# A change to a kernel

A Trainium2 kernel in raw Bass. Each change is traced through the code before it is run; then its result is given, and at the end why.

## The inputs

From the reference program:

~~~python
D_MODEL = 1024
BATCH = 1
SEQ = 256
DEPTH = 1
HEAD_DIM = 64
FOX_HEADS = 4
MLA_HEADS = 6
DIL_HEADS = 6
MLA_Q_RANK = 384
MLA_KV_RANK = 256
MLA_NOPE_DIM = 64
MLA_ROPE_DIM = 32
MLA_QK_DIM = MLA_NOPE_DIM + MLA_ROPE_DIM
MLA_V_DIM = 64
ROT_DIM = HEAD_DIM // 4
ROPE_THETA = 500000.0
DILATED_PATTERNS = ((128, 1), (512, 4), (2048, 16))
Q_BLOCK = 128
FOX_WIDTH = FOX_HEADS * HEAD_DIM
MLA_WIDTH = MLA_HEADS * MLA_V_DIM
DIL_WIDTH = DIL_HEADS * HEAD_DIM
MIX_WIDTH = FOX_WIDTH + MLA_WIDTH + DIL_WIDTH
MEM_TOKENS = 256
MEM_HEADS = 4
MEM_WIDTH = MEM_HEADS * HEAD_DIM
N_EXPERTS = 32
TOP_K = 4
D_EXPERT = 1024
SWIGLU_ALPHA = 1.702
SWIGLU_LIMIT = 7.0
MOE_CHUNK = 512
RMS_EPS = 1e-6
IN_SPLIT_SIZES = (FOX_WIDTH, FOX_WIDTH, FOX_WIDTH, FOX_HEADS,
                  MLA_Q_RANK, MLA_KV_RANK, MLA_ROPE_DIM,
                  DIL_WIDTH, DIL_WIDTH, DIL_WIDTH)
IN_SPLIT_POINTS = tuple(int(v) for v in np.cumsum(IN_SPLIT_SIZES)[:-1])
~~~

The reference program's inputs, by name, type and shape:

~~~text
x: float32 [1, 256, 1024]
mem: float32 [1, 256, 1024]
positions: int32 [1, 256]
g_mix: float32 [1, 1024]
w_in: float32 [1, 1024, 2596]
b_forget: float32 [1, 4]
g_qa: float32 [1, 64]
g_ka: float32 [1, 64]
g_cq: float32 [1, 384]
g_ckv: float32 [1, 256]
w_uq: float32 [1, 384, 576]
w_ukv: float32 [1, 256, 768]
g_qb: float32 [1, 96]
g_kb: float32 [1, 96]
g_qc: float32 [1, 64]
g_kc: float32 [1, 64]
g_group: float32 [1, 1024]
w_out: float32 [1, 1024, 1024]
g_xmem: float32 [1, 1024]
g_mem: float32 [1, 1024]
w_mq: float32 [1, 1024, 256]
w_mkv: float32 [1, 1024, 512]
g_qm: float32 [1, 64]
g_km: float32 [1, 64]
w_mo: float32 [1, 256, 1024]
g_ffn: float32 [1, 1024]
w_router: float32 [1, 1024, 32]
b_router: float32 [1, 32]
w_e1: float32 [1, 32, 1024, 2048]
b_e1: float32 [1, 32, 2048]
w_e2: float32 [1, 32, 1024, 1024]
b_e2: float32 [1, 32, 1024]
~~~

## The kernel

This version passes the check below. Parts that the changes do not touch are left out, as marked.

~~~python
import itertools
import math
import numpy as np
import concourse.bass as bass
from concourse import mybir
F32 = mybir.dt.float32
I32 = mybir.dt.int32
ALU = mybir.AluOpType
ACT = mybir.ActivationFunctionType
AX = mybir.AxisListType
P = 128
D = 1024
T = 256
NT = T // P
KC = D // P
# ... lines 16 to 24 left out
E = 32
F = 1024
SLOTS = 64
MAX_ROUNDS = T // SLOTS
STEPS = E * MAX_ROUNDS
# ... lines 30 to 36 left out
    _at += _w
IN_W = _at
CHUNKS = {"cq": ("cq", "cq", 65536), "ckv": ("ckv", "kr", 77824), "qk": ("qa", "ka", 0), "vf": ("va", "fa", 16384),
          "qc": ("qc", "qc", 24704), "kc": ("kc", "kc", 36992), "vc": ("vc", "vc", 49280)}
CHUNKS = {n: (COL[a][0], COL[b][1], at) for n, (a, b, at) in CHUNKS.items()}
UNIT_NAMES = [f"{k}{h}" for k, n in (("f", FOX_H), ("m", MLA_H), ("d", DIL_H)) for h in range(n)]
U_OF = {n: u for u, n in enumerate(UNIT_NAMES)}
W1_ROWS, W2_ROWS = 2, 4
W1_UNITS, W2_UNITS = KC // W1_ROWS, F // P // W2_ROWS
UNIT = 2 * F * W1_ROWS
RING = 10
# ... lines 48 to 54 stand in the diff
          w_mo, g_ffn, w_router, b_router, w_e1, b_e1, w_e2, b_e2, out):
    base = 16512
    def at(name, shape, off, dt=F32):
        return nc.alloc_sbuf_tensor_at(name, shape, dt, offset=base + off)
    ring = [at(f"ring{k}", [P, UNIT], 16384 * a) for k, a in enumerate((0, 1, 2, 3, 6, 7, 8, 9, 4, 5))]
    win = {n: at(f"w_in_{n}", [P, KC, b - a], o) for n, (a, b, o) in CHUNKS.items()}
    cqT = at("cq_T", [P, 3, T], 61568)
    ckvT = at("ckv_T", [P, 2, T], 96256)
    wmkv = at("w_mkv_sb", [P, KC, 512], 0)
    wout = at("w_out_sb", [P, KC, D], 16384)
    mlaT = at("mla_T", [P, 2, MLA_H, T], 65536)
    dilT = at("dil_T", [P, 2, 3, T], 77824)
# ... lines 67 to 72 left out
    gain1 = at("gain_mix", [P, D], 126560)
    foxT = at("fox_T", [P, 2, 2, T], 126560)
    wukv = at("w_ukv_sb", [P, 2, MLA_H * 128], 131072)
    memx = at("mem_sb", [P, NT, D], 131072)
    wmq = at("w_mq_sb", [P, KC, 256], 131072)
    wuq = at("w_uq_sb", [P, 3, MLA_H * QK], 139264)
    rtmp = at("rope_tmp", [P, 2, 2, MLA_H, ROPE], 139264)
    b1s = at("b1_rows", [2 * E, F], 139264)
    wmo = at("w_mo_sb", [P, 2, D], 139264)
    rope = at("rope_tab", [P, 8, NT, 16], 146176)
    gain0 = at("gains", [P, D], 147456)
    KVm = at("mem_kv", [P, NT, 512], 151552)
    memT = at("mem_kT", [P, 2, T], 155648)
    foxNB = at("fox_bias", [P, FOX_H, 384], 157696)
    qsq = at("mem_q_squares", [P, 2, T], 157696)
    qmT = at("mem_qT", [P, 2, T], 159744)
    omT = at("mem_oT", [P, 2, T], 161792)
    junk_x2 = at("squares_row", [P, D], 157696)
    Z = 163840
    X = at("x_sb", [P, NT, D], Z)
    H = at("h_sb", [P, NT, D], Z + 8192)
    b1T = at("b1_T", [P, E, 16], Z + 16384)
    hot = at("hot_slot", [P, NT, SLOTS], Z + 18432)
    hotg = at("hot_gate", [P, NT, P], Z + 18944)
    hotT = at("hot_gate_T", [P, T], Z + 19968)
    slot_of = at("slot_table", [P, NT, STEPS + 8], Z + 20992)
    gate_of = at("gate_table", [P, NT, STEPS + 8], Z + 22080)
    iota = at("iota", [P, P], Z + 23168)
    pick = at("picked", [P, 3, NT], Z + 23680)
    more = at("more_steps", [P, 2], Z + 23712, I32)
    more_i, more_groups = more[:, 0:1], more[:, 1:2]
    ident = at("ident", [P, P], Z + 23744)
    U = at("upper", [P, 3, P], Z + 24256)
    stat = at("stat", [P, 448], Z + 25792)
    gcol = at("gain_columns", [P, 2, KC], Z + 27584)
    gk = at("mem_gains", [P, HD], Z + 27648)
    qstat = at("mem_stat", [P, 8, NT * MEM_H], Z + 27904)
    router_w = at("w_router_sb", [P, KC, E], Z + 28160)
    late_smalls = at("late_gains", [P, 160], Z + 29184)
# ... lines 112 to 114 left out
                  ("b_forget", b_forget)]
    small_at = 0
    for n_, a_ in small_list:
        w_ = a_.shape[-1]
        SG[n_] = late_smalls[:, small_at:small_at + w_] if small_at < 160 else smalls[:, small_at - 160:small_at - 160 + w_]
        small_at += w_
    O = Z + 29824
    hT = at("h_T", [P, KC, T], O)
    SCR = at("scratch", [P, 2560], O + 8192)
    Sb, Pb, PTb = (SCR[:, 768 * k:768 * k + 768].rearrange("p (b n) -> p b n", b=2) for k in range(3))
    Pm = at("mem_probs", [P, NT, 4 * T], O + 8192)
    junk_x1 = Pm[:, 1, :]
    rt = at("route", [P, 8, NT, 36], O + 8192)
    rt_gateT = at("gate_T", [E, T], O + 10496)
    b2s = at("b2_sb", [E, D], O + 12288)
    Hs = at("hidden", [P, F], O)
    xgT = at("xg_T", [P, KC // 2, 2, SLOTS], O + 4096)
    xg = at("xg_rows", [P, D // 2], O + 6144)
    glu = at("glu", [P, KC // 2, 2, SLOTS], O + 8192)
    lin = at("lin", [P, KC // 2, 2, SLOTS], O + 10240)
    sig = at("sig", [P, KC // 2, 2, SLOTS], O + 12288)
    actT = at("act_T", [P, KC // 2, 2, SLOTS], O + 14336)
    Ys = at("y_sb", [P, D // 2], O + 16384)
    PS = nc.alloc_psum_tensor("banks", [P, 8, 512], F32)
    sems = {}
    def S(name):
        if name not in sems:
            sems[name] = nc.alloc_semaphore(name)
        return sems[name]
    V, G, A, TE = nc.vector, nc.gpsimd, nc.scalar, nc.tensor
    REQ = {"x": 2, "latents": 4, "fox": 16, "mla": 24, "mem": 2, "dil": 24, "mem_k": 8, "groups": 4, "group_d": 2,
           "x1_0": 1, "x1_1": 1, "x2_0": 1, "x2_1": 1}
    NREQ = sum(REQ.values())
    REQ_AT = dict(zip(REQ, itertools.accumulate(REQ.values(), initial=0)))
    REQ_NO = {n: k for k, n in enumerate(REQ)}
    def cols_of(kind, name):
# ... lines 151 to 181 left out
    def row_cols(q):
        a = P * W1_ROWS * (q // W1_ROWS) + q % W1_ROWS
        return slice(a, a + W1_ROWS * (P - 1) + 1, W1_ROWS)
    def hidden_cols(q, par):
        a = 2 * (P * W2_ROWS * (q // W2_ROWS) + q % W2_ROWS) + par
        return slice(a, a + 2 * W2_ROWS * (P - 1) + 1, 2 * W2_ROWS)
    class Banks:
        def __init__(self, first):
            self.first, self.n = first, 0
        def next(self):
            self.n += 1
            return PS[:, self.first + (self.n - 1) % 4, :]
    made, turned_no, left_no = {}, {}, {}
    def bank_of(name):
        return PS[:, 4 + (made[name] - 1) % 4, :]
# ... lines 197 to 201 left out
    def _(pe):
        product, turn = Banks(4), Banks(0)
# ... lines 204 to 210 left out
            if release is None:
                left_no[name] = len(left_no) + 1
                release = [("mm_out", left_no[name])]
            held[slot] = release
            return bank
        def turn_blocks(name, blocks, rows=P):
            bank = turn.next()
            turned_no[name] = turn.n
            if turn.n > 4:
                pe.wait_ge(S("turned_out"), turn.n - 4)
# ... lines 221 to 226 stand in the diff
        def multiply(name, lhs, rhs, n):
            bank = into(name)
            for c in range(n):
                l, r = lhs(c), rhs(c)
                ins = TE.matmul(bank[:, 0:r.shape[-1]], l, r, start=(c == 0), stop=(c == n - 1))
            ins.then_inc(S("mm_done"), 1)
        def rows(t):
            return lambda c: hT[:, c, t * P:(t + 1) * P]
        def project(n, t):
            if t == 0:
                pe.wait_ge(S(f"w_in_{n}_in"), 16)
            multiply(f"{n}{t}", rows(t), lambda c: win[n][:, c, :], KC)
        def score(name):
# ... lines 240 to 243 left out
            TE.matmul(bank[:, 0:cols - 256], q[:, 0:P], k[:, 0:cols - 256], start=True, stop=True)
            TE.matmul(bank[:, cols - 256:cols], q[:, P:2 * P], k[:, 0:256], start=True,
# ... lines 246 to 251 left out
        def value(name):
            u = U_OF[name]
            v = ATT[u][2]
            pe.wait_ge(S("turned_out"), turned_no["p_" + name])
            bank = into("value_" + name)
            for t, n_, at_ in ((0, 1, 0), (1, 2, 1)):
                for c in range(n_):
                    a = P * (at_ + c)
                    ins = TE.matmul(bank[:, HD * t:HD * t + HD], PTb[:, u % 2, a:a + P], v[c],
                                    start=(c == 0), stop=(c == n_ - 1))
            ins.then_inc(S("mm_done"), 1)
        def memory(name, t, a):
            multiply(f"{name}{t}", rows(t), lambda c: wmkv[:, c, a:a + 256], KC)
# ... lines 265 to 271 left out
        for t in range(NT):
            pe.wait_ge(S("turned_out"), turned_no[f"x{t}1"])
# ... lines 274 to 284 left out
        pe.wait_ge(S("turned_out"), turned_no["ckv"])
# ... lines 286 to 303 left out
        TE.matmul(bank[:, 0:4], U[:, 0, :], logf[:, 0, :], start=True, stop=True)
        TE.matmul(bank[:, 4:8], U[:, 2, :], logf[:, 0, :], start=True, stop=False)
        TE.matmul(bank[:, 4:8], U[:, 0, :], logf[:, 1, :], start=False, stop=True).then_inc(S("mm_done"), 1)
        for h in range(FOX_H):
            bank = into(f"bias{h}")
            TE.matmul(bank[:, 0:P], logfb[:, 0, h, :], U[:, 0, :], start=True, stop=True)
            TE.matmul(bank[:, P:2 * P], logfb[:, 0, h, :], U[:, 2, :], start=True, stop=False)
            TE.matmul(bank[:, P:2 * P], logfb[:, 1, h, :], U[:, 0, :], start=False,
                      stop=True).then_inc(S("mm_done"), 1)
        pe.wait_ge(S("turned_out"), turned_no["fox1"])
# ... lines 314 to 331 left out
        pe.wait_ge(S("turned_out"), turned_no["mla12"])
# ... lines 333 to 349 left out
        pe.wait_ge(S("turned_out"), turned_no["mem01"])
# ... lines 351 to 354 left out
        pe.wait_ge(S("turned_out"), turned_no["mem11"])
# ... lines 356 to 363 left out
        q0 = COL["qc"][0]
        for w in range(2):
            turn_blocks(f"dil{w}a", [proj[:, t, q0 + 384 * w + P * j:q0 + 384 * w + P * j + P] for j in range(2)
                                     for t in range(NT)])
            turn_blocks(f"dil{w}b", [proj[:, t, q0 + 384 * w + 2 * P:q0 + 384 * w + 3 * P] for t in range(NT)])
        value("m5")
        pe.wait_ge(S("turned_out"), turned_no["dil1b"])
        score("d0")
        score("d1")
        memory("mem_v", 1, 256)
# ... lines 374 to 379 stand in the diff
            turn_blocks(f"h{t}b", [H[:, t, 4 * P:5 * P]])
        value("d0")
        value("d1")
        pe.wait_ge(S("w_out_in"), 16)
        pe.wait_ge(S("turned_out"), turned_no["h1b"])
        merge("wo", 0, 0, range(5))
        score("d3")
        turn_p("d2")
        merge("wo", 0, 1, range(5))
        value("d2")
# ... lines 390 to 398 left out
        bank = turn.next()
        turned_no["b1"] = turn.n
        pe.wait_ge(S("turned_out"), turn.n - 4)
        for k in range(8):
            ins = TE.transpose(bank[:, 64 * k:64 * k + 64], b1s[:, hidden_cols(k // 2, k % 2)], ident[0:64, 0:64])
# ... lines 404 to 409 left out
        for t in range(NT):
            turn_blocks(f"hd{t}", [H[:, t, P * c:P * c + P] for c in range(5, KC)])
        def out_d(t, half):
            pe.wait_ge(S("turned_out"), turned_no[f"hd{t}"])
            merge("wd", t, half, range(5, KC))
        def turn_x_half(name, added_name, t, half):
            pe.wait_ge(S("mm_out"), left_no[f"{added_name}{t}{half}"])
            turn_blocks(f"{name}{t}{half}", [X[:, t, P * c:P * c + P] for c in range(4 * half, 4 * half + 4)])
# ... lines 418 to 420 left out
        def queries(t):
            bank = into(f"q{t}", [("q_left", t + 1)])
            for j in range(2):
                for c in range(KC):
                    if j == 0 and c % 4 == 0:
                        pe.wait_ge(S("turned_out"), turned_no[f"x1_{t}{c // 4}"])
                    ins = TE.matmul(bank[:, P * j:P * j + P], wmq[:, c, P * j:P * j + P], hT[:, c, t * P:(t + 1) * P],
                                    start=(c == 0), stop=(c == KC - 1))
            ins.then_inc(S("mm_done"), 1)
        def query_sums(t):
            pe.wait_ge(S("q_squared"), t + 1)
            bank = into(f"ss{t}")
            for j in range(2):
                ins = TE.matmul(bank[:, j:4:2], qsq[:, j, t * P:(t + 1) * P], halves, start=True, stop=True)
            ins.then_inc(S("mm_done"), 1)
        def mem_scores(t):
            pe.wait_ge(S("q_left"), t + 1)
            banks = [into(f"s{par}{t}", [("mem_exped", 4 * t + 2 * par + 2)]) for par in range(2)]
            for j in range(2):
                for par in range(2):
                    r = 64 * par
                    ins = TE.matmul(banks[par][:, T * j:T * j + T], qmT[r:r + 64, j, t * P:(t + 1) * P],
# ... lines 443 to 449 left out
        def mem_values(t):
            pe.wait_ge(S("turned_out"), turned_no[f"pm{t}1"])
            bank = into(f"o{t}", [("o_left", t + 1)])
            for j in range(2):
                for c in range(2):
                    for par in range(2):
                        a = 256 + 64 * (2 * j + par)
                        b = 512 * par + 256 * j + P * c
                        ins = TE.matmul(bank[64 * par:64 * par + 64, P * j:P * j + P], KVm[:, c, a:a + 64],
# ... lines 459 to 465 left out
        def route(t, half):
            if half == 0:
                into(f"router{t}")
            pe.wait_ge(S("turned_out"), turned_no[f"x2_{t}{half}"])
            for c in range(4 * half, 4 * half + 4):
                ins = TE.matmul(bank_of(f"router{t}")[:, 0:E], hT[:, c, t * P:(t + 1) * P], router_w[:, c, :],
                                start=(c == 0), stop=(c == KC - 1))
            if half == 1:
                ins.then_inc(S("mm_done"), 1)
        out_d(0, 0)
        out_d(0, 1)
        out_d(1, 0)
        turn_x("x1_", "wd", 0)
        out_d(1, 1)
        pe.wait_ge(S("w_mq_scaled"), 1)
        queries(0)
        turn_x("x1_", "wd", 1)
# ... lines 483 to 488 stand in the diff
        pe.wait_ge(S("w_mo_in"), 16)
# ... lines 490 to 495 stand in the diff
        pe.wait_ge(S("router_scaled"), 1)
        turn_x_half("x2_", "mo", 1, 0)
        route(0, 0)
        turn_x_half("x2_", "mo", 1, 1)
        route(0, 1)
# ... lines 501 to 506 stand in the diff
        TE.matmul(bank[:, E:2 * E], U[:, 2, :], mask[:, 0, 0:E], start=True, stop=False)
        pe.wait_ge(S("mask_ready"), 2)
        TE.matmul(bank[:, E:2 * E], U[:, 1, :], mask[:, 1, 0:E], start=False, stop=True).then_inc(S("mm_done"), 1)
        bank = into("count", [("counted", 1)])
        assert product.n % 4 == 1
        TE.matmul(bank[:, 0:E], U[:, 2, :], mask[:, 0, 0:E], start=True, stop=False)
        TE.matmul(bank[:, 0:E], U[:, 2, :], mask[:, 1, 0:E], start=False, stop=True).then_inc(S("mm_done"), 1)
        def turn_gates():
            pe.wait_ge(S("gate_ready"), 1)
            for t in range(NT):
                ins = TE.transpose(PS[0:E, B_HID, P * t:P * t + P], rt[:, 6, t, 0:E], ident[:])
            ins.then_inc(S("gates_turned"), 1)
        def gather(i):
            pe.wait_ge(S("hot_made"), i + 1)
            if not (isinstance(i, int) and i == 0):
                pe.wait_ge(S("xgT_out"), i)
            for t in range(NT):
                for h in range(2):
                    ins = TE.matmul(PS[SLOTS * h:SLOTS * h + SLOTS, B_GATHER, :], hot[:, t, :],
                                    H[:, t, 512 * h:512 * h + 512], start=(t == 0), stop=(t == NT - 1))
            ins.then_inc(S("gathered"), 1)
        def turn_gathered(i):
            pe.wait_ge(S("xg_out"), i + 1)
            for q in range(KC // 2):
                ins = TE.transpose(PS[:, B_GATHER, P * q:P * q + P], xg[:, row_cols(q)], ident[:])
            ins.then_inc(S("xg_turned"), 1)
        def turn_hot(i):
            pe.wait_ge(S("added"), NT * (i + 1))
            pe.wait_ge(S("hotg_made"), i + 1)
            for t in range(NT):
                ins = TE.transpose(PS[:, B_SCAT, t * P:(t + 1) * P], hotg[:, t, :], ident[:])
            ins.then_inc(S("hot_turned"), 1)
        def scatter(i, t, first=B_SCAT):
            pe.wait_ge(S("hotT_out"), i + 1)
            pe.wait_ge(S("y_out"), i + 1)
            if t and first == B_SCAT:
                pe.wait_ge(S("added"), NT * (i + 1) + t)
            for h in range(2):
                a = SLOTS * h
                ins = TE.matmul(PS[:, first + h, :], hotT[a:a + SLOTS, t * P:(t + 1) * P], Ys[a:a + SLOTS, :],
                                start=True, stop=True)
            ins.then_inc(S("scattered"), 1)
        def give_biases(t):
            if t:
                pe.wait_ge(S("added"), t)
            else:
                pe.wait_ge(S("gateT_out"), 1)
                pe.wait_ge(S("b2_in"), 16)
                pe.wait_ge(S("counted"), 1)
            for b in range(2):
                ins = TE.matmul(PS[:, B_SCAT + b, :], rt_gateT[:, t * P:(t + 1) * P], b2s[:, 512 * b:512 * b + 512],
                                start=True, stop=True)
            ins.then_inc(S("scattered"), 1)
        def multiply_w1(i, units, c):
            u, j = c // W1_ROWS, c % W1_ROWS
            slot, loads = units(u)
            if j == 0:
                pe.wait_ge(S(f"landed{slot}"), 16 * loads)
            if c == 0:
                pe.wait_ge(S("xgT_out"), i + 1)
                if not (isinstance(i, int) and i == 0):
                    pe.wait_ge(S("hidden_out"), i)
            left = xgT[:, c % 4, c // 4, :]
            for b in range(2):
                for h in range(2):
                    ins = TE.matmul(PS[SLOTS * h:SLOTS * h + SLOTS, B_W1 + b, :], left,
                                    ring[slot][:, 2 * F * j + F * h + 512 * b:2 * F * j + F * h + 512 * b + 512],
                                    start=(c == 0), stop=(c == KC - 1))
            if j == W1_ROWS - 1:
                ins.then_inc(S("w1_used"), 1)
        def multiply_w2(i, units, pair, last=False):
            for c in (2 * pair, 2 * pair + 1):
                k, j = c // W2_ROWS, c % W2_ROWS
                slot, loads = units(k)
                if j == 0:
                    pe.wait_ge(S(f"landed{slot}"), 16 * loads)
                elif last and j == 2:
                    pe.wait_ge(S(f"rest_landed{k}"), 16)
                if c == 0:
                    pe.wait_ge(S("act_ready"), i + 1)
                    if not (isinstance(i, int) and i == 0):
                        pe.wait_ge(S("y_out"), i)
                for h in range(2):
                    ins = TE.matmul(PS[SLOTS * h:SLOTS * h + SLOTS, B_W2, :], actT[:, c % 4, c // 4, :],
                                    ring[slot][:, D * j + 512 * h:D * j + 512 * h + 512],
                                    start=(c == 0), stop=(c == KC - 1))
                if j == W2_ROWS - 1:
                    ins.then_inc(S("w2_used"), 1)
        def turn_hidden(i):
# ... lines 596 to 598 left out
            for par in range(2):
                for q in range(KC // 2):
                    ins = TE.transpose(PS[:, B_HID + par, P * q:P * q + P],
                                       Hs[:, hidden_cols(q, par)], ident[:])
            ins.then_inc(S("hidden_turned"), 1)
        def first(n):
# ... lines 605 to 607 left out
        def step(g, q):
            i = GROUP * g + (2 + q)
            w1, w2 = of_group(g, PER_STEP * q), of_group(g, PER_STEP * q + W1_UNITS)
            for c in range(KC):
                multiply_w1(i, w1, c)
                if c == AT_TURN:
                    turn_hot(i - 2)
                if c in AT_SCATTER:
                    scatter(i - 2, AT_SCATTER.index(c))
                if c == AT_GATHER:
                    gather(i + 1)
                if c == AT_GATHER_TURN:
                    turn_gathered(i + 1)
            for k in range(KC // 2):
                multiply_w2(i - 1, w2, k)
                if k == AT_HIDDEN:
                    turn_hidden(i)
        pe.wait_ge(S("turned_out"), turn.n)
# ... lines 626 to 637 stand in the diff
                turn_gathered(1)
        for c in range(KC):
            multiply_w1(1, first(4), c)
            if c == 1:
                pe.wait_ge(S("more_known"), 1)
                turn_hidden(0)
            if c == AT_GATHER:
                gather(2)
            if c == AT_GATHER_TURN:
# ... lines 647 to 652 stand in the diff
        nn = GROUP * groups + 2
        with pe.Fori(0, groups) as g:
            for q in range(GROUP):
# ... lines 656 to 667 stand in the diff
    def _(sp):
        for t in range(NT):
            sp.dma_start(X[:, t, :], x[0, t * P:(t + 1) * P, :]).then_inc(S(f"x{t}_in"), 16)
        w_in_v = w_in[0].rearrange("(c p) n -> p c n", p=P)
        def load_w_in(n):
            a, b, _ = CHUNKS[n]
            sp.dma_start(win[n][:], w_in_v[:, :, a:b]).then_inc(S(f"w_in_{n}_in"), 16)
        load_w_in("cq")
        load_w_in("ckv")
        for name, a in small_list:
# ... lines 678 to 702 left out
        sp.wait_ge(S("mm_done"), made["mem_v1"])
        load_w1(0, 0, 0)
        sp.wait_ge(S("turned"), turned_no["b1"])
        sp.dma_start(wmo[:], w_mo[0].rearrange("(c p) n -> p c n", p=P)).then_inc(S("w_mo_in"), 16)
        sp.wait_ge(S("mm_done"), made["value_d5"])
        for u in range(2):
            load_w1(1, u, 4 + u)
        for k in range(W2_UNITS):
            load_w2(0, k, 8 + k)
        sp.wait_ge(S("mm_done"), made["wd11"])
        for u in (1, 2):
            load_w1(0, u, u)
        sp.wait_ge(S("turned"), turned_no["pm11"])
        sp.dma_start(b2s[:], b_e2[0]).then_inc(S("b2_in"), 16)
        sp.wait_ge(S("mm_done"), made["mo11"])
        load_w1(1, 2, 6)
        sp.wait_ge(S("squared"), REQ_NO["x2_1"] + 1)
        sp.wait_ge(S("rows_gained"), NT)
        load_w1(1, 3, 7)
        def wait_used(g, n):
            i = GROUP * g + (2 + n // PER_STEP)
            r = n % PER_STEP
            if r < W1_UNITS:
                sp.wait_ge(S("w1_used"), W1_UNITS * i + (r + 1))
            else:
                sp.wait_ge(S("w2_used"), W2_UNITS * i + (r - W1_UNITS + 1 - W2_UNITS))
        def load_group(g, first=False):
            for n in range(PER_STEP * GROUP):
                if first and n < RING:
# ... lines 732 to 741 left out
                if r < W1_UNITS:
                    load_w1(i % E if first else bass.ds(i % E, 1), r, slot)
                else:
                    load_w2((i - 1) % E if first else bass.ds((i - 1) % E, 1), r - W1_UNITS, slot)
        load_group(0, first=True)
        sp.wait_ge(S("more_known"), 1)
        groups = sp.value_load(more_groups[0:1, 0:1], min_val=0, max_val=sum(MORE) // GROUP) + (E - 2) // GROUP
        with sp.Fori(1, groups) as g:
            load_group(g)
        for k in range(W2_UNITS):
# ... lines 752 to 761 stand in the diff
        def link(ins):
            n[0] += 1
            ins.then_inc(S("pool_chain"), 1)
            pool.wait_ge(S("pool_chain"), n[0])
        inv = rope[:, 7, 0, :]
        for i in range(16):
            f = float(np.float32(THETA) ** np.float32(-2 * i / 32))
            G.memset(inv[:, i:i + 1], f)
        G.memset(U[:], 1.0)
        G.memset(NBs[:, 0, :], 0.0)
# ... lines 772 to 774 left out
        link(G.memset(ident[:], 0.0))
        G.affine_select(out=ident[:], in_=ident[:], pattern=[[-1, P]], compare_op=ALU.not_equal, fill=1.0,
# ... lines 777 to 799 left out
        for w in (1, 0):
            if w == 0:
                pool.wait_ge(S("mla_q_normed"), 1)
            for t in range(NT):
# ... lines 804 to 807 left out
                last = rotate(xv, cosv, sinv, a, b, 32)
                if (w, t) == (0, 1):
                    last.then_inc(S("mla_rotated"), 1)
                else:
                    link(last)
# ... lines 813 to 815 left out
        for t in range(NT):
# ... lines 817 to 822 left out
            last = rotate(xv, cosv, sinv, a, b, 16)
            if t == 1:
                last.then_inc(S("dil_rotated"), 1)
            else:
                link(last)
        pool.wait_ge(S("g_columns_in"), 32)
        pool.wait_ge(S("w_mq_in"), 16)
        G.tensor_tensor(wmq[:], wmq[:], gcol[:, 0, :].unsqueeze(2).to_broadcast([P, KC, 256]),
                        ALU.mult).then_inc(S("w_mq_scaled"), 1)
        pool.wait_ge(S("router_in"), 16)
        G.tensor_tensor(router_w[:], router_w[:], gcol[:, 1, :].unsqueeze(2).to_broadcast([P, KC, E]),
# ... lines 834 to 839 left out
        for t in range(NT):
            pool.wait_ge(S("mm_out"), left_no[f"mo{t}1"])
            G.tensor_tensor(H[:, t, :], X[:, t, :], gain0[:], ALU.mult).then_inc(S("rows_gained"), 1)
# ... lines 843 to 852 left out
        def hot_for_scatter(i, first=False):
            if not first:
# ... lines 855 to 864 left out
        hot_for_scatter(0, first=True)
        pool.wait_ge(S("more_known"), 1)
        nn = pool.value_load(more_i[0:1, 0:1], min_val=0, max_val=sum(MORE)) + E
        with pool.Fori(2, nn) as i:
            hot_for_gather(i + 1)
            hot_for_scatter(i - 1)
        hot_for_scatter(nn - 1)
    @blk.scalar
    def _(act):
        turned = Banks(0)
# ... lines 875 to 879 left out
        def leave(name, out_ap, k, cols, rows=P):
# ... lines 881 to 883 left out
            A.copy(out_ap, src[0:rows, 0:cols] if k is None else
                   src[0:rows, 0:cols].rearrange("p (a b) -> p a b", a=k)).then_inc(S("turned_out"), 1)
        def square(name, pieces):
# ... lines 887 to 890 left out
            for out_ap, in_ap, col in pieces:
                ins = A.activation(out_ap, in_ap, ACT.Square, accum_out=col) if col is not None else \
                    A.activation(out_ap, in_ap, ACT.Square)
# ... lines 894 to 904 left out
        def exps(name):
# ... lines 906 to 908 left out
            for t, (a, b) in enumerate([(0, cols - 256), (cols - 256, cols)]):
                c = 2 * (u % 2) + t
                ins = A.activation(Pb[:, u % 2, a:b], Sb[:, u % 2, a:b], ACT.Exp, bias=rowmax[:, c:c + 1],
# ... lines 912 to 915 left out
        square("x", [(SCR[:, 1024 * t:1024 * t + 1024], X[:, t, :], cols_of(0, "x")[:, t:t + 1]) for t in range(NT)])
# ... lines 917 to 919 left out
        A.activation(rope[:, 5], rope[:, 3], ACT.Sin, scale=0.5)
        A.activation(rope[:, 4], rope[:, 3], ACT.Sin).then_inc(S("sines"), 1)
# ... lines 922 to 944 left out
        A.activation(fe, fe, ACT.Exp, scale=-1.0).then_inc(S("forget_exped"), 1)
        act.wait_ge(S("forget_exped"), 1)
        A.activation(fe, fe, ACT.Ln, bias=1.0).then_inc(S("forget_log"), 1)
# ... lines 948 to 1017 left out
        def query_squares(t):
            act.wait_ge(S("q_left"), t + 1)
            A.activation(qsq[:, :, t * P:(t + 1) * P], qmT[:, :, t * P:(t + 1) * P],
                         ACT.Square).then_inc(S("q_squared"), 1)
        def mem_exps(t):
            act.wait_ge(S("probs_scaled"), t + 1)
            for par in range(2):
                for j in range(2):
                    k = 4 * t + 2 * par + j
                    A.activation(Pm[:, t, 512 * par + T * j:512 * par + T * j + T],
                                 bank_of(f"s{par}{t}")[:, T * j:T * j + T], ACT.Exp, bias=q_bias[:, k:k + 1],
# ... lines 1029 to 1032 left out
        def square_row(name, t, last, junk_row):
            act.wait_ge(S("mm_out"), left_no[last])
            square(name, [(junk_row, X[:, t, :], cols_of(0, name))])
# ... lines 1036 to 1042 left out
        def o_leaves(t):
            act.wait_ge(S("mm_done"), made[f"o{t}"])
            A.copy(omT[:, :, t * P:(t + 1) * P],
# ... lines 1046 to 1057 left out
        for half in range(2):
            act.wait_ge(S("mm_out"), left_no[f"mo1{half}"])
            ins = A.activation(junk_x2[:, 512 * half:512 * half + 512], X[:, 1, 512 * half:512 * half + 512], ACT.Square,
                               accum_out=x2_half[:, half:half + 1])
            if half == 1:
                ins.then_inc(S("squared"), 1)
            leave(f"x2_1{half}", hT[:, 4 * half:4 * half + 4, P:2 * P], 4, 512)
        act.wait_ge(S("logits_ready"), 1)
        for t in range(NT):
            ins = A.activation(rt[:, 4, t, 0:E], rt[:, 0, t, 0:E], ACT.Exp, bias=rt[:, 2, t, 0:1])
        ins.then_inc(S("gates_exped"), 1)
        def gates_leave():
            act.wait_ge(S("gates_turned"), 1)
            A.copy(rt_gateT[:], PS[0:E, B_HID, 0:T]).then_inc(S("gateT_out"), 1)
        def xg_leaves(i):
            act.wait_ge(S("gathered"), i + 1)
            if not (isinstance(i, int) and i == 0):
                act.wait_ge(S("xg_turned"), i)
            A.copy(xg[:], PS[:, B_GATHER, :]).then_inc(S("xg_out"), 1)
        def xgT_leaves(i):
            act.wait_ge(S("xg_turned"), i + 1)
            if not (isinstance(i, int) and i == 0):
                act.wait_ge(S("w1_used"), W1_UNITS * i)
            A.copy(xgT[:].rearrange("p q h s -> p (q h s)"), PS[:, B_GATHER, :]).then_inc(S("xgT_out"), 1)
        def hidden_leaves(i):
            act.wait_ge(S("w1_used"), W1_UNITS * (i + 1))
            if not (isinstance(i, int) and i == 0):
                act.wait_ge(S("hidden_turned"), i)
            A.copy(Hs[:], PS[:, B_W1:B_W1 + 2, :].rearrange("p b n -> p (b n)")).then_inc(S("hidden_out"), 1)
        def gate_leaves(i):
            act.wait_ge(S("glu_ready"), i + 1)
            if not (isinstance(i, int) and i == 0):
                act.wait_ge(S("act_ready"), i)
            A.activation(sig[:], glu[:], ACT.Sigmoid, scale=ALPHA).then_inc(S("sig_ready"), 1)
        def y_leaves(i):
            act.wait_ge(S("w2_used"), W2_UNITS * (i + 1))
            act.wait_ge(S("scattered"), NT * (i + 1))
            A.copy(Ys[:], PS[:, B_W2, :]).then_inc(S("y_out"), 1)
        def hot_leaves(i):
            act.wait_ge(S("hot_turned"), i + 1)
            A.copy(hotT[:], PS[:, B_SCAT, 0:T]).then_inc(S("hotT_out"), 1)
# ... lines 1099 to 1102 left out
        hidden_leaves(0)
        xgT_leaves(1)
        gate_leaves(0)
        xg_leaves(2)
        hidden_leaves(1)
        xgT_leaves(2)
        nn = act.value_load(more_i[0:1, 0:1], min_val=0, max_val=sum(MORE)) + E
        with act.Fori(2, nn) as i:
            y_leaves(i - 2)
            gate_leaves(i - 1)
            hot_leaves(i - 2)
# ... lines 1114 to 1124 stand in the diff
        chain = [0]
        req = [0]
        left = [0]
        def link(ins):
            chain[0] += 1
            ins.then_inc(S("dve_chain"), 1)
            dve.wait_ge(S("dve_chain"), chain[0])
        def take(name):
            bank = product.next()
            assert made[name] == product.n
# ... lines 1135 to 1163 left out
        def head_sums(name, src, out_ap):
            squared(name)
            V.tensor_reduce(out_ap, src, AX.X, ALU.add).then_inc(S("squares_read"), 1)
# ... lines 1167 to 1174 left out
        def project(n, t):
            a, b, _ = CHUNKS[n]
# ... lines 1177 to 1181 left out
        def score(name):
# ... lines 1183 to 1192 left out
            for t, (a, e) in enumerate([(0, cols - 256), (cols - 256, cols)]):
                ins = V.tensor_reduce(rowmax[:, c + t:c + t + 1], Sb[:, u % 2, a:e], AX.X, ALU.max, negate=True)
# ... lines 1195 to 1204 left out
        def add_out(name):
            b = take(name)
            t, half = int(name[2]), int(name[3])
            ap = X[:, t, 512 * half:512 * half + 512]
            V.tensor_tensor(ap, ap, b, ALU.add).then_inc(S("mm_out"), 1)
        dve.wait_ge(S("g_mix_in"), 16)
        for t in range(NT):
            dve.wait_ge(S(f"x{t}_in"), 16)
            V.tensor_tensor(H[:, t, :], X[:, t, :], gain1[:], ALU.mult).then_inc(S("x_rows"), 1)
# ... lines 1214 to 1227 left out
        link(V.scalar_tensor_tensor(out=r, in0=kf, scalar=-c1, in1=ang, op0=ALU.mult, op1=ALU.add))
        link(V.scalar_tensor_tensor(out=r, in0=kf, scalar=-c2, in1=r, op0=ALU.mult, op1=ALU.add))
        link(V.scalar_tensor_tensor(out=r, in0=kf, scalar=-c3, in1=r, op0=ALU.mult, op1=ALU.add))
# ... lines 1231 to 1244 left out
        yx = roots("x", [(0, 2, D)])
# ... lines 1246 to 1326 left out
        ym = roots("mem", [(0, 2, D)])
# ... lines 1328 to 1366 left out
        link(V.scalar_tensor_tensor(out=gk[:], in0=SG["g_km"], scalar=HD ** -0.5, in1=SG["g_qm"],
                                    op0=ALU.mult, op1=ALU.mult))
# ... lines 1369 to 1404 left out
        def shift(t):
            squared(f"x1_{t}")
            req[0] += 1
            link(V.tensor_scalar(x1_eps[:, t:t + 1], cols_of(0, f"x1_{t}"), EPS / D, EPS * EPS, ALU.mult, ALU.add))
# ... lines 1409 to 1411 left out
        def query_roots(t):
            a = slice(4 * t, 4 * t + 4)
# ... lines 1414 to 1418 left out
        def mem_peaks(t):
            for par in range(2):
                k = 4 * t + 2 * par
                b = take(f"s{par}{t}").rearrange("p (j m) -> p j m", j=2)
                ins = V.tensor_reduce(q_peak[:, k:k + 2], b, AX.X, ALU.max, negate=True)
            link(ins)
            a = slice(4 * t, 4 * t + 4)
            V.tensor_tensor(q_bias[:, a], q_peak[:, a], q_y[:, a], ALU.mult).then_inc(S("probs_scaled"), 1)
        def mem_norm(t):
            for par in range(2):
# ... lines 1429 to 1432 left out
                V.tensor_tensor(p, p, q_inv[:, k:k + 2].unsqueeze(2).to_broadcast([P, 2, T]),
                                ALU.mult).then_inc(S("probs_normed"), 1)
        L, top, rep, ex, mask, gate, rank = rt[:, 0], rt[:, 1], rt[:, 3], rt[:, 4], rt[:, 5], rt[:, 6], rt[:, 7]
        def choose(t):
            V.scalar_tensor_tensor(out=L[:, t, 0:E], in0=take(f"router{t}")[:, 0:E], scalar=y2[t], in1=SG["b_router"],
# ... lines 1438 to 1441 left out
            V.tensor_tensor(mask[:, t, 0:E], L[:, t, 0:E], rep[:, t, 0:E], ALU.not_equal).then_inc(S("mask_ready"), 1)
# ... lines 1443 to 1446 left out
        query_leaves(0)
        query_roots(0)
        mem_peaks(0)
        shift(1)
        query_leaves(1)
        mem_norm(0)
        query_roots(1)
        mem_peaks(1)
        mem_norm(1)
        product.next()
        add_out("mo00")
        add_out("mo01")
        V.memset(L[:, :, E:], 3e38)
        squared("x2_0")
        roots("x2_0", [(0, 1, D)])
        product.next()
        add_out("mo10")
        add_out("mo11")
        squared("x2_1")
        assert REQ_NO["x2_1"] == req[0]
        req[0] += 1
        x2_v, x2_y, x2_w = (cols_of(kind, "x2_1") for kind in (1, 2, 3))
        link(V.tensor_scalar(x2_v, x2_half[:, 0:1], 1.0 / D, EPS, ALU.mult, ALU.add))
        link(V.scalar_tensor_tensor(out=x2_v, in0=x2_half[:, 1:2], scalar=1.0 / D, in1=x2_v, op0=ALU.mult, op1=ALU.add))
        newton(x2_v, x2_y, x2_w)
        choose(0)
# ... lines 1473 to 1475 left out
        link(V.scalar_tensor_tensor(out=rank[:, :, 0:E], in0=b[:, 0:2 * E].rearrange("p (t e) -> p t e", t=NT),
                                    scalar=1.0, in1=mask[:, :, 0:E], op0=ALU.add, op1=ALU.mult))
        dve.sem_inc(S("mm_out"), 1)
        dve.wait_ge(S("tables_clear"), 1)
        link(V.tensor_scalar(slot_of[:, :, 0:E], rank[:, :, 0:E], -1.0, None, ALU.add))
        for t in range(NT):
            ins = V.tensor_scalar(hot[:, t, :], iota[:, 0:SLOTS], slot_of[:, t, 0:1], y2[t], ALU.is_equal, ALU.mult)
        ins.then_inc(S("hot_made"), 1)
        V.tensor_scalar(rt[:, 2, :, 0:1], top[:, :, 4:5], -1.0, None, ALU.mult).then_inc(S("logits_ready"), 1)
        for r in range(1, MAX_ROUNDS):
            V.tensor_scalar(slot_of[:, :, E * r:E * r + E], rank[:, :, 0:E], -1.0 - SLOTS * r, None, ALU.add)
        dve.wait_ge(S("gates_exped"), 1)
        link(V.tensor_tensor(ex[:, :, 0:E], ex[:, :, 0:E], mask[:, :, 0:E], ALU.mult))
        link(V.tensor_reduce(rt[:, 2, :, 8], ex[:, :, 0:E], AX.X, ALU.add))
        link(V.reciprocal(rt[:, 2, :, 9], rt[:, 2, :, 8]))
        V.tensor_tensor(gate[:, :, 0:E], ex[:, :, 0:E], rt[:, 2, :, 9:10].to_broadcast([P, NT, E]),
                        ALU.mult).then_inc(S("gate_ready"), 1)
        dve.wait_ge(S("gate_ready"), 1)
        for r in range(MAX_ROUNDS):
            ins = V.tensor_copy(gate_of[:, :, E * r:E * r + E], gate[:, :, 0:E])
        ins.then_inc(S("tables_made"), 1)
        most = rt[:, 2, 0, 12:20]
        b = take("count")
        V.tensor_reduce(most[:, 0:1], b[:, 0:E], AX.X, ALU.max).then_inc(S("counted"), 1)
        dve.wait_ge(S("counted"), 1)
        for r in range(1, MAX_ROUNDS):
            ins = V.tensor_scalar(most[:, r:r + 1], most[:, 0:1], SLOTS * r + 0.5, float(MORE[r]), ALU.is_gt, ALU.mult)
        link(ins)
        link(V.tensor_tensor(most[:, 4:5], most[:, 1:2], most[:, 2:3], ALU.add))
        link(V.tensor_tensor(most[:, 4:5], most[:, 4:5], most[:, 3:4], ALU.add))
        V.tensor_copy(more_i, most[:, 4:5])
        V.tensor_scalar(more_groups, most[:, 4:5], 1.0 / GROUP, None, ALU.mult).then_inc(S("more_known"), 1)
        def add(i, t, first=B_SCAT):
            dve.wait_ge(S("scattered"), NT * (i + 1) + t + 1)
            V.tensor_tensor(X[:, t, :], X[:, t, :], PS[:, first:first + 2, :].rearrange("p b n -> p (b n)"),
                            ALU.add).then_inc(S("added"), 1)
        def glu_sum(i):
            bias = [b1T[:, bass.ds(i % E, 1), par:16:2].rearrange("p a (h q) -> p (a q) h", h=2).unsqueeze(3)
                    .to_broadcast([P, KC // 2, 2, SLOTS]) for par in range(2)]
            hidden = [PS[:, B_HID + par, :].rearrange("p (q h s) -> p q h s", q=KC // 2, h=2) for par in range(2)]
# ... lines 1516 to 1520 left out
            V.tensor_scalar(glu[:], glu[:], LIMIT, None, ALU.min).then_inc(S("glu_ready"), 1)
            dve.wait_ge(S("lin_summed"), n)
            V.tensor_scalar(lin[:], lin[:], LIMIT, -LIMIT, ALU.min, ALU.max).then_inc(S("lin_ready"), 1)
            dve.wait_ge(S("lin_ready"), n)
            dve.wait_ge(S("glu_ready"), n)
            V.scalar_tensor_tensor(out=lin[:], in0=lin[:], scalar=1.0, in1=glu[:], op0=ALU.add,
                                   op1=ALU.mult).then_inc(S("glu_lin_ready"), 1)
        def activate(i):
            n = i + 1
            dve.wait_ge(S("sig_ready"), n)
            dve.wait_ge(S("glu_lin_ready"), n)
# ... lines 1532 to 1541 stand in the diff
            activate(i - 1)
            for t in range(NT):
                add(i - 2, t)
        glu_sum(nn - 1)
        activate(nn - 1)
        for t in range(NT):
            add(nn - 2, t)
        for t in range(NT):
# ... lines 1550 to 1557 stand in the diff
        "w_mo", "g_ffn", "w_router", "b_router", "w_e1", "b_e1", "w_e2", "b_e2"]
_OUTS = [((1, T, D), "float32")]
def kernel(**inputs):
    import numpy as _np
    import concourse.bacc as _bacc
    from concourse import mybir as _mybir
    from concourse.bass_utils import run_bass_kernel_spmd as _run
    nc = _bacc.Bacc("TRN2", target_bir_lowering=False, num_devices=1)
    arrays, args = {}, []
    for name in _INS:
        a = _np.ascontiguousarray(inputs[name])
# ... lines 1569 to 1577 left out
~~~

## The check

Each version is built for the chip and then run in the instruction-level simulator with its race detector on. The run must end, and the outputs must be finite and agree with the reference within bounds. A version can fail by a data race, a semaphore race, a deadlock, NaN or inf, wrong values, a read of memory that it has not written, or a refusal by the build. The simulator fills memory that was never written with NaN and refuses most reads of bytes that still belong to an earlier tile. The race detector takes semaphore waits and drains, with what follows from them, as order. Queue order serves between TensorE's matmuls and transposes, except in the row-tile case below; on another engine it does not order a compute instruction's write after an earlier compute instruction's read, whatever the distance. It also counts as data races, when nothing orders them, two engines on one PSUM bank and 32-partition quadrant, reads included; two matmuls from different row tiles of one tiling mode into one bank and quadrant; and two Pool instructions in which different Q7 cores both read or both write the same 16 partitions, the cores being counted from each operand's start partition. A wait on an engine's compute instruction covers its earlier compute instructions. Most reads of SBUF or PSUM bytes last written under another tensor's name are refused, padding included.

## Change 1, to the kernel above

~~~diff
--- before.py
+++ after.py
@@ -48,7 +48,7 @@
 GROUP = 5
 PER_STEP = W1_UNITS + W2_UNITS
 MORE = (0, 35, 30, 35)
-AT_TURN, AT_SCATTER, AT_GATHER, AT_GATHER_TURN, AT_HIDDEN = 1, (3, 5), 4, 6, 2
+AT_TURN, AT_SCATTER, AT_GATHER, AT_GATHER_TURN, AT_HIDDEN = 1, (3, 5), 4, 6, 1
 B_W1, B_W2, B_SCAT, B_GATHER, B_HID = 0, 2, 3, 5, 6
 def build(nc, x, mem, positions, g_mix, w_in, b_forget, g_qa, g_ka, g_cq, g_ckv, w_uq, w_ukv,
           g_qb, g_kb, g_qc, g_kc, g_group, w_out, g_xmem, g_mem, w_mq, w_mkv, g_qm, g_km,
@@ -221,6 +221,10 @@
             for k, src in enumerate(blocks):
                 ins = TE.transpose(bank[0:rows, P * k:P * k + P], src, ident[:])
             ins.then_inc(S("turned"), 1)
+        def keep_busy(n):
+            pe.wait_ge(S("turned_out"), turn.n - 3)
+            for _ in range(n):
+                TE.matmul(PS[:, turn.n % 4, 0:P], ident[:], ident[:], start=True, stop=True)
         def turn_rows(name, src, t):
             for half in range(2):
                 turn_blocks(f"{name}{t}{half}", [src[:, t, P * c:P * c + P] for c in range(4 * half, 4 * half + 4)])
@@ -374,6 +378,7 @@
         turn_p("d0")
         score("d2")
         turn_p("d1")
+        keep_busy(7)
         pe.wait_ge(S("groups_normed"), 1)
         for t in range(NT):
             turn_blocks(f"h{t}a", [H[:, t, P * c:P * c + P] for c in range(4)])
@@ -483,6 +488,7 @@
         query_sums(0)
         mem_scores(0)
         queries(1)
+        keep_busy(5)
         turn_probs(0)
         query_sums(1)
         mem_scores(1)
@@ -490,6 +496,7 @@
         mem_values(0)
         mem_out(0)
         turn_probs(1)
+        keep_busy(2)
         mem_values(1)
         turn_x("x2_", "mo", 0)
         mem_out(1)
@@ -501,6 +508,7 @@
         route(1, 0)
         route(1, 1)
         mask = rt[:, 5]
+        keep_busy(5)
         bank = into("ranks")
         pe.wait_ge(S("mask_ready"), 1)
         TE.matmul(bank[:, 0:E], U[:, 1, :], mask[:, 0, 0:E], start=True, stop=True)
@@ -626,12 +634,11 @@
         pe.wait_ge(S("mm_out"), len(left_no))
         pe.wait_ge(S("rows_gained"), NT)
         gather(0)
+        keep_busy(2)
         turn_gathered(0)
         turn_gates()
         for c in range(KC):
             multiply_w1(0, first(0), c)
-            if c in (3, 5):
-                give_biases(c // 5)
             if c == AT_GATHER:
                 gather(1)
             if c == AT_GATHER_TURN:
@@ -647,6 +654,8 @@
                 turn_gathered(2)
         for k in range(KC // 2):
             multiply_w2(0, first(8), k)
+            if k in (0, 2):
+                give_biases(k // 2)
             if k == AT_HIDDEN:
                 turn_hidden(1)
         groups = pe.value_load(more_groups[0:1, 0:1], min_val=0, max_val=sum(MORE) // GROUP) + (E - 2) // GROUP
@@ -656,12 +665,13 @@
                 step(g, q)
         last_units = of_group(groups, 0)
         turn_hot(nn - 2)
+        multiply_w2(nn - 1, last_units, 0, last=True)
         scatter(nn - 2, 0)
-        multiply_w2(nn - 1, last_units, 0, last=True)
+        multiply_w2(nn - 1, last_units, 1, last=True)
         scatter(nn - 2, 1)
-        for k in range(1, KC // 2):
-            multiply_w2(nn - 1, last_units, k, last=True)
+        multiply_w2(nn - 1, last_units, 2, last=True)
         turn_hot(nn - 1)
+        multiply_w2(nn - 1, last_units, 3, last=True)
         scatter(nn - 1, 0)
         scatter(nn - 1, 1, B_W1)
     @blk.sync
@@ -752,10 +762,11 @@
             wait_used(groups - 1, PER_STEP * GROUP - RING + k)
             sp.dma_start(ring[k][:, 0:2 * D], w2_v[E - 1, k, :, 0:2 * D]).then_inc(S(f"landed{k}"), 16)
             sp.dma_start(ring[k][:, 2 * D:], w2_v[E - 1, k, :, 2 * D:]).then_inc(S(f"rest_landed{k}"), 16)
-        for t in range(NT):
-            sp.wait_ge(S("tile_done"), t + 1)
-            sp.dma_start(out[0, t * P:(t + 1) * P, :], X[:, t, :]).then_inc(S("stored"), 16)
-        sp.wait_ge(S("stored"), 16 * NT)
+        for k in range(2 * NT):
+            t, a = k // 2, slice(512 * (k % 2), 512 * (k % 2) + 512)
+            sp.wait_ge(S("half_done"), k + 1)
+            sp.dma_start(out[0, t * P:(t + 1) * P, a], X[:, t, a]).then_inc(S("stored"), 16)
+        sp.wait_ge(S("stored"), 32 * NT)
     @blk.gpsimd
     def _(pool):
         n = [0]
@@ -1114,11 +1125,11 @@
             xg_leaves(i + 1)
             hidden_leaves(i)
             xgT_leaves(i + 1)
+        gate_leaves(nn - 1)
         y_leaves(nn - 2)
-        gate_leaves(nn - 1)
         hot_leaves(nn - 2)
+        hot_leaves(nn - 1)
         y_leaves(nn - 1)
-        hot_leaves(nn - 1)
     @blk.vector
     def _(dve):
         product = Banks(4)
@@ -1532,10 +1543,10 @@
             if not (isinstance(i, int) and i == 0):
                 dve.wait_ge(S("w2_used"), W2_UNITS * i)
             V.tensor_tensor(actT[:], lin[:], sig[:], ALU.mult).then_inc(S("act_ready"), 1)
-        for t in range(NT):
-            add(-1, t)
         glu_sum(0)
         activate(0)
+        for t in range(NT):
+            add(-1, t)
         nn = dve.value_load(more_i[0:1, 0:1], min_val=0, max_val=sum(MORE)) + E
         with dve.Fori(2, nn) as i:
             glu_sum(i - 1)
@@ -1550,8 +1561,9 @@
             dve.wait_ge(S("added"), NT * nn)
             dve.wait_ge(S("scattered"), NT * nn + t + 1)
             first = (B_SCAT, B_W1)[t]
-            V.tensor_tensor(X[:, t, :], X[:, t, :], PS[:, first:first + 2, :].rearrange("p b n -> p (b n)"),
-                            ALU.add).then_inc(S("tile_done"), 1)
+            for half in range(2):
+                a = slice(512 * half, 512 * half + 512)
+                V.tensor_tensor(X[:, t, a], X[:, t, a], PS[:, first + half, :], ALU.add).then_inc(S("half_done"), 1)
     block.__exit__(None, None, None)
 _INS = ["x", "mem", "positions", "g_mix", "w_in", "b_forget", "g_qa", "g_ka", "g_cq", "g_ckv", "w_uq", "w_ukv",
         "g_qb", "g_kb", "g_qc", "g_kc", "g_group", "w_out", "g_xmem", "g_mem", "w_mq", "w_mkv", "g_qm", "g_km",
~~~

### Trace

1. Hunks in order.
- `AT_HIDDEN` 2→1: moves `turn_hidden`, banks 6 and 7.
- New `keep_busy(n)`: waits `turned_out`, writes `PS[:, turn.n % 4, 0:P]`, reads `ident`.
- Calls `keep_busy(7)`, `(5)`, `(2)`, `(5)` before the MoE, and `(2)` after `gather(0)`.
- `give_biases` leaves `multiply_w1(0)` (c = 3, 5) for `multiply_w2(0)` (k = 0, 2). It touches `rt_gateT`, `b2s`, banks 3 and 4, `scattered`, `b2_in`.
- PE tail: scatters and `turn_hot(nn - 1)` interleaved differently with the last w2.
- SP: `tile_done` becomes `half_done`, four stores, final wait `32 * NT`.
- ACT tail: `gate_leaves(nn - 1)` first, `hot_leaves(nn - 1)` before `y_leaves(nn - 1)`.
- DVE: `add(-1, t)` goes behind `glu_sum(0)` and `activate(0)`. The last adds are split in halves.

2. `AT_HIDDEN` = 1. Can PE block itself? In `step`, all eight `multiply_w1(i, ...)` are issued before w2(i-1). `hidden_leaves(i)` waits `w1_used` at 4(i+1), all of it issued. Of the ACT items ahead of it, `xg_leaves(i+1)` needs `gathered`, issued at c = 4. `act_ready` at i, needed by w2(i-1), comes from `activate(i-1)`, whose hidden turn was in the previous step. The first lines of `turn_hidden` are left out, but no w2 pair 2 feeds `hidden_out`. No cycle is seen.

3. `keep_busy` bank. With turn.n = n it writes bank n % 4. The next turn, n+1, takes `first + (n+1-1) % 4`, the same bank, and waits `turned_out` ≥ n+1-4 = n-3. The helper waits `turn.n - 3`, the same value. For n = 10: bank 2, last used by turn 7, left at `turned_out` 7. The bank has been left, and the following turn is also a TensorE write with K = 128. `ident` was already read by earlier transposes, and fp32 [128,128] operands with a 128-column output fit one bank. `turn.n` does not move, so the counts of `turned_out` stay as they were.

4. Could a `keep_busy` wait block? Call (7) sits just before turns that need the same count. Call (2) comes before `mem_values(1)`, which waits for `pm11`. Call (5) before `ranks` follows `route(1, 1)`, which waits for `x2_11`. The last follows `pe.wait_ge(S("turned_out"), turn.n)`. The first `(5)`, after `queries(1)`, needs only leaves three turns old. Its write lies in banks 0..3 while products use 4..7. This closes.

5. Tail on PE, ACT and DVE. PE: turn_hot(nn-2), w2 pair 0 (waits `act_ready` nn and `y_out` nn-1), scatter(nn-2,0), pair 1, scatter(nn-2,1), pair 2, turn_hot(nn-1), pair 3, two scatters. ACT: `gate_leaves(nn-1)` needs `glu_ready` nn from DVE's `glu_sum(nn-1)`. `y_leaves(nn-2)` needs `w2_used` 2(nn-1) and `scattered` 2(nn-1), both issued in the last step. Then `hot_leaves(nn-2)` frees scatter(nn-2,0). DVE reaches `add(nn-2, 0)` after `activate(nn-1)`, so `added` reaches 2(nn-1)+1 for scatter(nn-2,1). No cycle.

6. Does `hot_leaves(nn-1)` overwrite `hotT` while scatter(nn-2,1) reads it, now that `y_leaves(nn-1)` no longer precedes it? It waits `hot_turned` nn. That increment is on a transpose issued behind scatter(nn-2,1), and `turn_hot(nn-1)` also waits `added` 2·nn. Matmuls complete in program order by the Trainium skill's TensorE page, so the read is over. `Ys` is rewritten only after `scattered` ≥ 2·nn. Closed.

7. Output halves. `half_done` reaches 1..4; SP waits k+1 for k = 0..3, and X[t, half] is added once before its store. Four DMAs of 16 give 64 = 32·2. Banks are first + half: 3, 4, then 0, 1, as the scatters wrote. Closed.

8. `give_biases`, scheduling. DVE now runs glu_sum(0), activate(0), add(-1,0), add(-1,1). PE: w2(0) k = 0 waits `act_ready` 1; then give_biases(0) raises `scattered` to 1; k = 1, turn_hidden(1); k = 2, give_biases(1) waits `added` 1. add(-1,0) waits `scattered` ≥ 1. `y_leaves(0)` waits `scattered` 2. No deadlock. Banks 3 and 4 are idle, and `counted` guards bank 4.

9. `give_biases`, operands. Are their bytes still theirs? Offsets from O:
- rt_gateT: 10496, T·4 = 1024 bytes, up to 11520, partitions 0..31.
- b2s: 12288, D·4 = 4096 bytes, up to 16384, partitions 0..31.
- glu: 4·2·64·4 = 2048 bytes, 8192..10240.
- lin: 10240..12288. sig: 12288..14336. actT: 14336..16384.

So `rt_gateT` lies inside `lin`, and `b2s` is exactly `sig` plus `actT`.

10. Before the change, DVE had to pass `add(-1, 1)`, i.e. `scattered` ≥ 2, before `glu_sum(0)`. Both give_biases matmuls were then complete, and with them the wait `pe.wait_ge(S("b2_in"), 16)`. `sig` follows `glu_ready`, so everything overlaying the two operands came later. The change removes that barrier.

11. Writes now, in run order. DVE's glu_sum(0) writes `lin`. ACT's `gate_leaves(0)` writes `sig` after `glu_ready` 1. DVE writes `actT`. Is the DMA `sp.dma_start(b2s[:], b_e2[0])` ordered before `sig`? Its only signal is `b2_in`. The printed wait on `b2_in` stands in give_biases(0), which PE reaches after w2(0) k = 0, behind `act_ready` 1, hence after `sig`. The chain to `sig` (`hidden_out`, `hidden_turned`, `glu_ready`) passes PE only through waits on `landed` of other DMAs. The Trainium skill's DMA page says completion is not FIFO per issuing engine, and the loads waited for in that chain (slots 0 to 4) are issued before b2s, so their semaphores say nothing about b2s. SP waits nothing on `b2_in` either. The DMA write of b2s and ACT's write of sig[0:32] are unordered, as is the `actT` half. Lines 1099-1102 and 1516-1520 are left out; on the printed lines nothing else waits for `b2_in`.

12. A second consequence: give_biases(0) executes after `act_ready` 1. It reads `rt_gateT` bytes last written as `lin`, and `b2s` bytes last written as `sig` and `actT`. That is a stale read under another name on every schedule, and the biases would be garbage values. It happens later than the `sig` write.

13. Weighing. The helper, the tail and the stores hold. The bias move breaks two things: the unordered pair b2s DMA / `sig` write, present on every schedule and met at `gate_leaves(0)`; then the read of overwritten operands in give_biases(0). The earlier event is the race. If the detector took the b2s load as complete by then, the stale read would come first instead. The forecast is a data race, with the stale read as the runner-up.

Verdict before the run: it fails with a data race (chance of passing: 3 in 100).

### Result

The version failed with a data race.

~~~text
RaceCondition: Single-core race (core 0)
WRITE(sig_126) without proper synchronization with prior op WRITE(b2_sb_120) that updates b2_in to 16, but this WRITE only waited on b2_in >= 0. The prior op is SDMA packets on HWDGE queue of SP (qSPDynamicHW) engines 0,1,2,3,4,5,6,7,8,9,10,11,12,13,14,15 (#38 on engine 0).
Prior Instruction I-1801 :  SP DMACopy wait:S[turned]>=55 out=[dt.float32@b2_sb_120_set:[[1024, 32], [1, 1024]]] in=[dt.float32@in_b_e2_dram_set:[[1024, 32], [1, 1024]]] queue=qSPDynamicHW mode=Copy oob_is_err=True cce_op=AluOpType.bypass single_packet=False ant_dge_precooked=True  update:S[b2_in]+=16
Current Instruction I-2660 : ACT Activation wait:S[glu_ready]>=1 out=[dt.float32@sig_126_set:[[512, 128], [1, 512]]] in=[dt.float32@glu_124_set:[[512, 128], [1, 512]], 0, 1.702, 0] func=ActivationFunctionType.Sigmoid  update:S[sig_ready]++1
~~~

## Trying a fix

Step 11 found it: `WRITE(b2_sb_120)`, updating `b2_in` to 16, is the prior DMA, and ACT's `WRITE(sig_126)`, waiting only `glu_ready` 1, the current write. Step 12's stale reads need mending too. Restoring both bias placement and DVE order restores step 10's barrier; either alone blocks.

~~~diff
--- before.py
+++ after.py
@@ -640,4 +640,6 @@
         for c in range(KC):
             multiply_w1(0, first(0), c)
+            if c in (3, 5):
+                give_biases(c // 5)
             if c == AT_GATHER:
                 gather(1)
@@ -655,6 +657,4 @@
         for k in range(KC // 2):
             multiply_w2(0, first(8), k)
-            if k in (0, 2):
-                give_biases(k // 2)
             if k == AT_HIDDEN:
                 turn_hidden(1)
@@ -1544,8 +1544,8 @@
                 dve.wait_ge(S("w2_used"), W2_UNITS * i)
             V.tensor_tensor(actT[:], lin[:], sig[:], ALU.mult).then_inc(S("act_ready"), 1)
+        for t in range(NT):
+            add(-1, t)
         glu_sum(0)
         activate(0)
-        for t in range(NT):
-            add(-1, t)
         nn = dve.value_load(more_i[0:1, 0:1], min_val=0, max_val=sum(MORE)) + E
         with dve.Fori(2, nn) as i:
~~~

`add(-1, 1)` again waits for `scattered` 2, so the `b2_in` wait and both bias reads precede writes to `lin`, `sig` and `actT`. The counts of `scattered` and `added` stay the same. `keep_busy`, `AT_HIDDEN`, the reordered tail and the half stores remain, and the first race may have hidden a fault there. The warm-up in a possible bank 3 precedes `gateT_out`, which `give_biases(0)` awaits. A pass is likely. Chance of passing: 93 in 100.

The patched version passed the check.

The pass bears out the joint cause: the race is gone and no second fault shows. No run tested either order hunk alone, but printed lines show both blocks. With only the bias placement restored, `give_biases(1)` waits for `added` 1. That add stands behind `activate(0)`, which waits for `sig_ready` 1, and on ACT `gate_leaves(0)` stands behind `hidden_leaves(0)`, whose wait for `w1_used` 4 needs products that PE issues after `give_biases(1)`. With only the DVE order restored, the adds wait for `give_biases(0)`, which stands behind the wait for `act_ready` 1. The patched version was not run on a chip. The patch cures the fault but gives up two parts of the change: the biases inside `multiply_w2(0)` and the adds behind `activate(0)`. The helper, `AT_HIDDEN`, the tail and the half stores remain.

## Why change 1 failed

The deciding rule is the checker's: only semaphore waits and drains, with what follows from them, order a DMA's write against a compute engine's later write. The Trainium skill's DMA page agrees that only the full completion count means that the data has landed. Before the change, the adds' wait for `scattered` 2 protected these lines.

A chip would be harmed: the semaphores force `lin`, `sig` and `actT` to be written before the bias matmuls read those bytes, giving wrong biases (not run).

The trace in hindsight. The forecast was right. Steps 10 and 11 decided it, and both hold: the removed barrier of `scattered` 2, then the unordered pair, which is the one that the message names. The spans in step 9 recount correctly.

The result settles the doubt in step 11 about unseen waits on `b2_in` ahead of this write: the message shows `b2_in` >= 0. Step 2 leaned on the unprinted head of `turn_hidden`; the patched version keeps `AT_HIDDEN` at 1 and passes. The second fault, step 12's read of overwritten operands, was not reached by the failing run. Step 12 says too much of `b2s`: by step 11 its load is unordered against `sig` and `actT`, so a late load could leave the right bytes there. The bytes of `rt_gateT` written as `lin` do not depend on that load. The patched version lacks it, since both bias matmuls again come before `glu_sum(0)`.

To carry over. When a consumer is moved later past other work, list the buffers overlaid on its operands and check that each of their first writes still follows the consumer's read and its wait on the loading DMA.
